# A change to a kernel

A Trainium2 kernel in raw Bass. Each change is traced through the code before it is run; then its result is given, and at the end why.

## The inputs

From the reference program:

~~~python
D_MODEL = 1024
BATCH = 1
SEQ = 256
DEPTH = 2
N_MIXERS = 2
N_RET_LAYERS = (DEPTH + 1) // 2
N_MLA_LAYERS = DEPTH // 2
ROPE_BASE = 10000.0
NORM_EPS = 1e-6
RET_HEADS = 4
RET_QK_DIM = D_MODEL // RET_HEADS
RET_V_DIM = 2 * RET_QK_DIM
RET_WIDTH = RET_HEADS * RET_V_DIM
RET_CHUNK = 128
MLA_HEADS = 16
MLA_NOPE = 128
MLA_ROPE = 64
MLA_V = 128
Q_LORA = 3 * D_MODEL // 4
KV_LORA = D_MODEL // 4
MLA_WIDTH = MLA_HEADS * MLA_V
Q_BLOCK = 128
PLE_DIM = 256
DEPTH_2 = 1
CONV_CH = D_MODEL // 2
CONV_K = 31
CONV_GROUPS = 8
POOL_CH = D_MODEL // 2
POOL_WINDOWS = (2, 4, 8, 16)
N_POOL_GROUPS = len(POOL_WINDOWS)
POOL_GROUP_CH = POOL_CH // N_POOL_GROUPS
POOL_GROUP_OUT = D_MODEL // N_POOL_GROUPS
N_BRANCH = 2
COL_A_VAL = CONV_CH
COL_A_GATE = 2 * CONV_CH
COL_POOL = 2 * CONV_CH + POOL_CH
COL_GATE_A = COL_POOL + D_MODEL
IN_COLS = COL_POOL + N_BRANCH * D_MODEL
D_FF = ((8 * D_MODEL // 3 + 127) // 128) * 128
FFN_K = 3
ALPHA = (2.0 * DEPTH_2) ** 0.25
LN_EPS = 1e-5
def setup_inputs(seed=0):
    out = dict(first_inputs(seed))
    for name, value in second_inputs(seed + 1).items():
        if name != "x":
            out[name + "_2"] = value
    return out
def setup_inputs(seed=0):
    import zlib
    import numpy as np
    out = dict(_drawn_inputs(seed))
    spreads = {}
    factors = {'post_norm_g': 2.781,
     'ret_gn_g': 3.234,
     'mla_q_norm_g': 5.723,
     'mla_kv_norm_g': 3.746,
     'b_ada_2': 8.0,
     'w_dw_a_2': 3.903,
     'b_dw_a_2': 8.0,
     'ln_a_g_2': 35.102,
     'ln_a_b_2': 64.0,
     'w_pw_a_2': 3.651,
     'pool_scale_2': 64.0,
     'ln1_b_2': 2.856,
     'b_dw_f_2': 27.409,
     'ln2_b_2': 2.832}
    for name, (base, spread) in spreads.items():
        noise = np.random.default_rng([zlib.crc32(name.encode()), seed]).standard_normal(out[name].shape)
        drawn = base * np.exp(spread * noise) if base else spread * noise
        out[name] = __import__('jax').numpy.asarray(drawn.astype(out[name].dtype))
    for name, factor in factors.items():
        out[name] = (out[name] * factor).astype(out[name].dtype)
    return out
~~~

## The kernel

This version passes the check below. Parts that the changes do not touch are left out, as marked.

~~~python
from contextlib import ExitStack
import numpy as np
import concourse.bass as bass
from concourse import mybir
F32 = mybir.dt.float32
F32R = mybir.dt.float32r
I32 = mybir.dt.int32
ALU = mybir.AluOpType
AX_X = mybir.AxisListType.X
ACT = mybir.ActivationFunctionType
P = 128
T = 256
D = 1024
DT = D // P
RING = 4
# ... lines 16 to 21 left out
WINDOWS = (2, 4, 8, 16)
# ... lines 23 to 47 left out
B_WA = B_PG1 + 8
B_WP = B_WA + 8
B_WG = B_WP + 4
B_POOL = B_WG + 16
# ... lines 52 to 54 left out
B_DN = B_UP + 2 * FF_TILES
B_END = B_DN + FF_TILES
SPARE = {B_HEAD + 4: 0, B_PG0 + 4: 2, B_PG0 + 5: 3, B_PG0 + 6: 4, B_PG0 + 7: 5, B_WA + 4: 0, B_WA + 5: 1, B_UP + 4: 0, B_UP + 5: 1}
def row_block(b):
    if b < B_RO:
        return b % 12 in range(4, 8)
    if B_GRP <= b < B_MO:
# ... lines 62 to 67 stand in the diff
    return 16 * sum(SPARE[x] == SPARE[b] and x <= b for x in SPARE)
A_HEAD = 0
A_MG = A_HEAD + 2 * RET_HEADS
A_GRP = A_MG + 2
A_WP = A_GRP + 24
A_WG = A_WP + 2
A_UP = A_WG + 8
# ... lines 75 to 85 left out
def program(nc, x_in, pre_in, p_in, pos_in, cols_in, rows_in, mask_in, tri_in, cnt_in, ident_in, ada_in, c_row, g_rows, w, out):
    ctx = ExitStack()
    with ctx:
# ... lines 89 to 92 left out
        raw = sb("raw", [P, RING, 1024])
        whi = sb("whi", [P, RING, 1024 + SLOT_PAD], F32R)
        wlo = sb("wlo", [P, RING, 1024 + SLOT_PAD], F32R)
# ... lines 96 to 99 left out
        H = sb("H", [P, DT, 2, T], F32R)
        Y = sb("Y", [P, FF_TILES, 2, T], F32R)
        S = sb("S", [P, 4, 2, T], F32R)
        Hh, Hl = H[:, :, 0, :], H[:, :, 1, :]
        Yh, Yl = Y[:, :, 0, :], Y[:, :, 1, :]
        Sh, Sl = S[:, :, 0, :], S[:, :, 1, :]
        Z = sb("Z", [P, DT, T])
        G = sb("G", [P, 16, T])
# ... lines 108 to 116 left out
        ones = sb("ones", [P, P])
# ... lines 118 to 121 left out
        SGT = sb("SGT", [P, 2, 512])
# ... lines 123 to 131 left out
        mhalf = sb("mhalf", [P, 2])
        rs = sb("rs", [P, 2, 2])
        bst = sb("bst", [P, 2, 12])
        mv = sb("mv", [P, 2, 2])
        def flat(a):
            return a.rearrange("p a t -> p (a t)")
        WT = flat(Z[:]).rearrange("p (t d) -> p t d", t=2)
        ROW_A, ROW_B, ROW_C, ROW_D = (flat(G[:, 4 * n:4 * n + 4, :]) for n in range(4))
        ROW_G1, ROW_G2 = flat(maskd[:]), flat(TAB[:])
        SQ = WK[:, 8:16, :]
        Q, K = WK[:, 0:2, :], WK[:, 2:4, :]
        V = WK[:, 4:8, :].rearrange("p a t -> p (a t)").rearrange("p (t v) -> p t v", t=2)
        AT = WK[:, 16:18, :].rearrange("p a t -> p (a t)")
        TA = WK[:, 12:14, :]
        TB = WK[:, 14:16, :]
        SG = G[:, 0:4, :]
        YF = G[:, 4:8, :]
        KR = WK[:, 17, :]
        SHQ = shuf[:].rearrange("p (a t) -> p a t", a=2)
        QN, KN = WK[:, 0:4, :], WK[:, 8:12, :]
        QR = WK[:, 12:14, :]
        SM = WK[:, 14:17, :].rearrange("p a t -> p (a t)").rearrange("p (s n) -> p s n", s=2)
        PT = Z[:, 0:3, :].rearrange("p a t -> p (a t)").rearrange("p (s n) -> p s n", s=2)
        YG = Z[:, 4:8, :]
        TC = SGT
# ... lines 157 to 161 left out
        PO = crow[:].rearrange("p (c t) -> p c t", c=4)
# ... lines 163 to 166 left out
        posi, posf = WK[:, 0, :].bitcast(I32), G[:, 12, :]
        rk, rt = WK[:, 16:18, :], WK[:, 4:6, :]
        mk, mt, mp = G[:, 8:10, :], G[:, 10:12, :], G[:, 14:16, :]
# ... lines 170 to 172 left out
        M0, M1, M2, M3 = bank[4:8]
        CT = PB[2][:].rearrange("p (c t) -> p c t", c=4)
        raw_loaded = [sem(f"raw_loaded{s}") for s in range(RING)]
        lo_done, hi_done, pe_done = sem("lo_done"), sem("hi_done"), sem("pe_done")
        act_free, dve_free = sem("act_free"), sem("dve_free")
# ... lines 178 to 189 left out
        sq_ready, stat_ready, root_done, rstd_ready = sem("sq_ready"), sem("stat_ready"), sem("root_done"), sem("rstd_ready")
        mean_psum, centred, t_ready = sem("mean_psum"), sem("centred"), sem("t_ready")
        conv_sum = sem("conv_sum")
# ... lines 193 to 213 left out
        pool_step, pooled, pooled_hi, pooled_ready = sem("pool_step"), sem("pooled"), sem("pooled_hi"), sem("pooled_ready")
# ... lines 215 to 225 left out
        def pair(a, t):
            return a[:, 2 * t:2 * t + 2, :]
        def wide(b):
            return b.rearrange("p (a t) -> p a t", a=2)
        def parts_of(b, n=1024):
            if b in KEPT:
                k = KEPT.index(b)
                a = Y[:, 4 * k:4 * k + 4, :, :].rearrange("p k c t -> p (k c t)")
                return a[:, 0:n], a[:, 1024:1024 + n]
            o = 0 if row_block(b) else STRIP_AT
            return whi[:, b % RING, o:o + n], wlo[:, b % RING, o:o + n]
# ... lines 237 to 240 left out
        def block_in(b, n):
            return spare_in(SPARE[b])[:, 0:n] if b in SPARE else raw[:, b % RING, 0:n]
# ... lines 243 to 248 left out
        def f32(a):
            return a.bitcast(F32)
# ... lines 251 to 258 left out
        def _(sp):
            def load(base, src, n, per=0, i=0):
                s = base % RING
                sp.wait_ge(lo_done, base + 1 + per * i)
                sp.dma_start(raw[:, s, 0:n], src).then_inc(raw_loaded[s], 16)
# ... lines 264 to 268 left out
            def load_some(base, name, j0, j1):
                blocks, n = w[name], w[name].shape[2]
                for j in range(j0, j1):
                    load(base + j, blocks[j], n)
            def load_spare(b, src):
                sp.dma_start(spare_in(SPARE[b]), src).then_inc(spare_loaded[SPARE[b]], 16)
# ... lines 275 to 278 left out
            def load_plain_loop(base, name, count, per):
                with sp.Fori(0, count) as i:
                    for j in range(per):
                        sp.wait_ge(pe_done, base + j + 1 + per * i)
                        load(base + j, w[name][bass.ds(per * i + j, 1)].rearrange("b p n -> p (b n)"), 1024, per, i)
            def load_all(base, name):
                load_some(base, name, 0, w[name].shape[0])
# ... lines 286 to 303 left out
            load_some(B_RO, "ret_out", 0, 12)
# ... lines 305 to 307 left out
            load_some(B_RO, "ret_out", 12, 16)
            load_all(B_PJ0, "proj0")
            load_some(B_PG0, "ple_gate0", 0, 2)
            load_spare(B_PG0 + 4, w["ple_gate0"][4])
            load_spare(B_PG0 + 5, w["ple_gate0"][5])
            load_some(B_PG0, "ple_gate0", 2, 4)
# ... lines 314 to 325 left out
            def load_group(o, i, gates):
# ... lines 327 to 332 left out
                for j in range(gates):
                    load(B_GRP + 12 * o + 8 + j, one("mla_gate", 4 * i + 4 * o + 2 + j), 1024, 12, i)
            with sp.Fori(0, 3) as i:
                load_group(0, i, 4)
            load_group(3, 0, 2)
            load_some(B_MO, "mla_out", 0, 8)
            sp.wait_ge(mo_gated, MLA_HEADS + 1)
            load_row(ROW_A, R_POST1, row_a)
            load_some(B_MO, "mla_out", 8, 16)
            load_all(B_PJ1, "proj1")
            load_some(B_PG1, "ple_gate1", 0, 4)
            store_gate(1)
            load_some(B_PG1, "ple_gate1", 4, 8)
            load_gate(1, ROW_G2, row_g2)
            load_some(B_WA, "conv_in", 0, 4)
            sp.wait_ge(ada_used, 2 + 48)
            load_spare(B_WA + 4, w["conv_in"][4])
            load_spare(B_WA + 5, w["conv_in"][5])
# ... lines 351 to 358 stand in the diff
            sp.wait_ge(merged_t, 4)
            load_row(ROW_A, R_LN1G, row_a)
            load_row(ROW_B, R_LN1B, row_b)
            load_some(B_UP, "up", 0, 4)
            sp.wait_ge(lo_done, RING + B_WA + 6)
            load_spare(B_UP + 4, w["up"][4])
            load_spare(B_UP + 5, w["up"][5])
# ... lines 366 to 369 left out
            load_all(B_DN, "down")
            finish(sp)
        @block.tensor
        def _(pe):
            mm = nc.tensor.matmul
            def products(base, parts, per=0, i=0, before=(), done=1):
                s = base % RING
                pe.wait_ge(lo_done, base + RING + 1 + per * i)
                for n, (t, a, o, start, stop) in enumerate(parts):
# ... lines 379 to 381 left out
                    mm(o, whi[:, s, c], a[:, 0, :], start=start, stop=False)
                    mm(o, whi[:, s, c], a[:, 1, :], start=False, stop=False)
                    last = mm(o, wlo[:, s, c], a[:, 0, :], start=False, stop=stop)
                if done:
                    last.then_inc(pe_done, 1)
            def plain_strip(base, o, t, before=(), done=1):
                s = base % RING
                pe.wait_ge(raw_loaded[s], raw_count(base))
                for k in range(8):
# ... lines 391 to 393 left out
                    last = mm(o[:, tok(t)], raw[:, s, c], WT[:, t, c], start=(k == 0), stop=(k == 7))
                if t == 1:
                    last.then_inc(pe_done, done)
            def plain_strips(one, two, t, before):
                for base, _ in (one, two):
                    pe.wait_ge(raw_loaded[base % RING], raw_count(base))
                for k in range(8):
                    pe.wait_ge(*before[k])
                    c = slice(k * P, k * P + P)
                    last = mm(one[1][:, tok(t)], raw[:, one[0] % RING, c], WT[:, t, c], start=(k == 0), stop=(k == 7))
                    mm(two[1][:, tok(t)], raw[:, two[0] % RING, c], WT[:, t, c], start=(k == 0), stop=(k == 7))
                if t == 1:
                    last.then_inc(pe_done, 1)
            def plain_tokens(base, o, per=0, i=0):
                s = base % RING
                pe.wait_ge(raw_loaded[s], raw_count(base) + 16 * (per // RING) * i)
                for k in range(8):
                    c = slice(k * P, k * P + P)
                    last = mm(o.rearrange("p (t m) -> p t m", t=2), raw[:, s, c], WT[:, :, c], start=(k == 0), stop=(k == 7))
                last.then_inc(pe_done, 1)
            def strip(base, o, a, per=0, i=0, before=()):
                products(base, [(k, a[:, k, :, :], o, k == 0, k == 7) for k in range(8)], per, i, before)
            def free_a(k, per=0, i=0):
                pe.wait_ge(act_free, k + 1 + per * i)
                return GA[k % 2]
# ... lines 419 to 421 left out
            def halves(b):
                return b[:, 0:T], b[:, T:2 * T]
            def h_waits(u):
                return [(turn_lo, 2 * u + 3)] + [None] * 3 + [(turn_lo, 2 * u + 4)]
            def loaded(base):
                pe.wait_ge(lo_done, base + RING + 1)
            def row_products(base, o, t, a, k0, start, stop, ks=(0, 1)):
                hi, lo = parts_of(base)
                for k in ks:
                    c = slice(512 * k, 512 * k + 512)
                    mm(o, a[:, k0 + k, 0, tok(t)], hi[:, c], start=start and k == 0, stop=False)
                    mm(o, a[:, k0 + k, 0, tok(t)], lo[:, c], start=False, stop=False)
                    last = mm(o, a[:, k0 + k, 1, tok(t)], hi[:, c], start=False, stop=stop and k == 1)
                return last
            def half(n, t, h):
                return PB[n + t][:, 512 * h:512 * h + 512]
            def token_pass(base, t, h, a, j0, n, before=(), flip=0):
                for j in range(j0, n):
# ... lines 440 to 444 left out
                    last = row_products(b, half(2, t, h ^ flip), t, a, 2 * j, j == 0, j == n - 1)
                    if t == 1:
                        last.then_inc(pe_done, 1)
                if t == 0:
                    last.then_inc(tok_done, 1)
# ... lines 450 to 457 left out
            def hold(b, n):
                for _ in range(n):
                    mm(b[:, 0:P], ones[:], ones[:], start=True, stop=True)
            def turn_tile(u, t, src, b, qs=(0, 1)):
                for q in qs:
                    pe.wait_ge(wt_ready, 2 * (u + t) + q + 1)
                    for k in range(4):
                        last = nc.tensor.transpose(b[:, 512 * q + P * k:512 * q + P * k + P],
                                                   src[:, t, 512 * q + P * k:512 * q + P * k + P], ident[:])
                    last.then_inc(turned_psum, 1)
            def tile_waits(u, t):
                return [(turn_lo, 2 * (u + t) + 1), None, (turn_lo, 2 * (u + t) + 2)]
            def conv_mean():
                pe.wait_ge(conv_sum, 2)
                mm(M2[:, 0:T], ones[:], CS[:, 0, :], start=True, stop=True).then_inc(mean_psum, 1)
            def conv_squares():
                pe.wait_ge(conv_sum, 3)
                for k in range(2):
                    last = mm(M3[:, 0:T], ones[:], SQ[:, k, :], start=(k == 0), stop=(k == 1))
                last.then_inc(stat_ready, 1)
            def out_part(base, y0, flip, j0, j1):
                both_tokens(base, 0, Y, 8, j1, [(y_ready, y0 + j // 2 + 1) if j % 2 == 0 else None for j in range(8)], flip, j0)
            def out_product(base, y0, flip=0, free=None, j0=0):
                out_part(base, y0, flip, j0, 8)
                if free is not None:
                    pe.wait_ge(*free)
                both_tokens(base, 1, Y, 8, 4, (), flip)
                token_pass(base, 0, 1, Y, 4, 8, (), flip)
                token_pass(base, 1, 1, Y, 4, 8, (), flip)
# ... lines 487 to 492 left out
            def gate_rows(base, u, h):
                token_pass(base, 0, h, H, 0, 4, tile_waits(u, 0))
                token_pass(base, 1, h, H, 0, 4, tile_waits(u, 1))
            def strips_a(base, a, count, v=None):
                with pe.Fori(0, count) as i:
                    for j in range(4):
                        if j % 2 == 0:
                            b = free_a(a + j // 2, 2, i)
                        strip(base + j, halves(b)[j % 2], H, 4, i, h_waits(v) if v is not None and j == 0 else ())
            def strips_d(base, d, count, v):
                with pe.Fori(0, count) as i:
                    for j in range(4):
                        if j % 2 == 0:
                            b = free_d(d + j // 2, 2, i)
                        strip(base + j, halves(b)[j % 2], H, 4, i, h_waits(v) if j == 0 else ())
# ... lines 508 to 512 left out
            first = halves(free_d(V_HEAD))
# ... lines 514 to 518 left out
            strip(B_HEAD + 2, halves(b)[0], H, before=h_waits(U_PRE0))
            strip(B_HEAD + 3, halves(b)[1], H)
            def head_strips(n0, i):
                for j in range(4):
                    if j % 2 == 0:
                        b = free_d(V_HEAD + 2 * n0 + j // 2, 2, i)
                    strip(B_HEAD + 12 * n0 + j, halves(b)[j % 2], H, 12, i)
            def head_rest(n0, i):
                pe.wait_ge(groot, i + n0 + 1)
                for j in range(4):
                    base = B_HEAD + 12 * n0 + 4 + j
                    s = base % RING
                    pe.wait_ge(lo_done, base + RING + 1 + 12 * i)
                    for k in range(2):
                        kk = 2 * j + k
                        c = slice(512 * k, 512 * k + 512)
                        for t, o in ((0, M0), (1, M1)):
# ... lines 536 to 538 left out
                            last = mm(o, Hl[:, kk, tt], whi[:, s, c], start=False, stop=(kk == 7))
                    last.then_inc(pe_done, 1)
# ... lines 541 to 544 left out
                for d in range(2):
                    last = mm(M2[:, T:T + P], K[:, d, P:T], Q[:, d, P:T], start=(d == 0), stop=(d == 1))
                last.then_inc(at_ready, 1)
# ... lines 548 to 552 left out
                for t in range(4):
# ... lines 554 to 556 left out
                    last = mm(o[:, P:T], V[:, 1, c], AT[:, T:T + P], start=False, stop=True)
                    if t % 2 == 1:
                        last.then_inc(o_ready, 1)
# ... lines 560 to 563 left out
                mm(GA[0][:, 0:T], ones[:], SQ[:, 0, :], start=True, stop=True).then_inc(gstat, 1)
# ... lines 565 to 571 left out
            pe.wait_ge(act_free, A_MG + 2)
            projection(B_PJ0, 0)
            turn_tile(U_PLE0, 1, X, PB[3])
            token_pass(B_PG0, 0, 0, H, 0, 4, tile_waits(U_PLE0, 0))
            token_pass(B_PG0, 0, 1, H, 0, 4)
            token_pass(B_PG0, 1, 0, H, 0, 4, tile_waits(U_PLE0, 1))
            for j in range(4):
                if j == 2:
                    turn_tile(U_PRE1, 0, WT, PB[0])
                row_products(B_PG0 + 4 + j, half(2, 1, 1), 1, H, 2 * j, j == 0, j == 3).then_inc(pe_done, 1)
# ... lines 582 to 590 left out
            row_products(B_MIN + 3, half(2, 0, 0), 0, H, 6, False, True, (1,)).then_inc(tok_done, 1)
            turn_tile(U_PRE1, 1, WT, PB[1], (1,))
            token_pass(B_MIN, 1, 0, H, 0, 4, tile_waits(U_PRE1, 1))
# ... lines 594 to 601 left out
            def group(o, i, gates):
# ... lines 603 to 609 left out
                pe.wait_ge(act_free, at(A_GRP + 1, 6))
# ... lines 611 to 613 left out
                pe.wait_ge(lo_done, base + 1 + RING + 1 + 12 * i)
                for k in range(2):
                    c = slice(512 * k, 512 * k + 512)
                    for t, v in ((0, M0), (1, M1)):
# ... lines 618 to 620 left out
                        last = mm(v, Sl[:, 2 + k, tt], whi[:, s, c], start=False, stop=(k == 1))
                last.then_inc(pe_done, 1)
# ... lines 623 to 625 left out
                def gate_strip(j, k0=0, k1=8):
                    if k1 - k0 < 8:
                        if k0 == 0:
                            pe.wait_ge(act_free, at(A_GRP + 5 + j, 6))
                        products(base + 8 + j, [(k, H[:, k, :, :], halves(GA[j])[0], k == 0, k == 7) for k in range(k0, k1)],
                                 done=int(k1 == 8))
                    elif gates == 4:
                        if j % 2 == 0:
                            pe.wait_ge(act_free, at(A_GRP + 5 + j // 2, 6))
                        strip(base + 8 + j, halves(GA[j // 2])[j % 2], H, 12, i)
                    elif j < gates:
                        pe.wait_ge(act_free, at(A_GRP + 5 + j, 6))
                        strip(base + 8 + j, halves(GA[j])[0], H, 12, i)
                def scores(h0):
# ... lines 640 to 652 left out
                    for h in (h0, h0 + 1):
                        mm(GD[h % 2][:, second], QN[:, h, P:T], KN[:, h, 0:T], start=False, stop=True).then_inc(s_psum, 1)
# ... lines 655 to 662 left out
                def values(h):
# ... lines 664 to 669 left out
                    mm(b[:, P:T], V[:, 1, c], PT[:, h % 2, T:T + P], start=False, stop=True).then_inc(mo_psum, 1)
# ... lines 671 to 673 left out
                pe.wait_ge(act_free, at(A_GRP + 3, 6))
                latent_strip(4, GA[0][:, 0:T])
                latent_strip(5, GA[0][:, T:2 * T])
                pe.wait_ge(act_free, at(A_GRP + 4, 6))
                latent_strip(6, GA[1][:, 0:T])
                pe.wait_ge(qr_ready, at(4, 2))
                pe.wait_ge(act_free, at(A_GRP + 5, 6))
# ... lines 681 to 684 left out
                pe.wait_ge(act_free, at(A_GRP + 6, 6))
# ... lines 686 to 708 left out
            with pe.Fori(0, 3) as i:
# ... lines 710 to 713 left out
            pe.wait_ge(act_free, A_WP + 2)
# ... lines 715 to 719 left out
            first = halves(free_d(V_WA))
            plain_strip(B_WA, first[0], 0, [(shifted_a, k + 1) for k in range(8)])
            plain_strip(B_WA + 1, first[1], 0)
            turn_tile(U_LNA, 1, WT, PB[3])
            third = halves(free_d(V_WA + 1))[0]
            plain_strip(B_WA + 2, third, 0)
            plain_strip(B_WA, first[0], 1, [(shifted_a, k + 9) for k in range(4)] + [(shifted_d, k + 1) for k in range(4)])
            plain_strip(B_WA + 1, first[1], 1)
            plain_strip(B_WA + 2, third, 1)
            for j in range(3, 8):
                if j % 2 == 0:
                    b = free_d(V_WA + j // 2)
                else:
                    b = GD[j // 2 % 2]
                strip(B_WA + j, halves(b)[j % 2], H, before=h_waits(U_LNA) if j == 3 else ())
# ... lines 735 to 756 stand in the diff
            products(B_POOL, [(n, S[:, n // 2, :, :], halves(bank[2 + n // 2])[n % 2], True, True)
                              for n in range(8)])
            for j in range(4):
                if j < 2:
                    pe.wait_ge(act_free, A_UP + 1 + j)
                else:
                    pe.wait_ge(dve_free, V_POOL + 2 + j - 1)
                b = bank[j]
                products(B_PW + j, [(4 * n + k, Y[:, k, :, :], halves(b)[n], k == 0, k == 3)
                                    for n in range(2) for k in range(4)],
                         before=((conv_ready, 1), None, (conv_ready, 2)) if j == 0 else ())
            both_tokens(B_WO, 0, H, 4, 4, [(merged_lo, j + 1) for j in range(4)])
            token_pass(B_WO, 0, 1, H, 0, 4)
            token_pass(B_WO, 1, 1, H, 0, 4)
            hold(GA[0], 14)
            turn_tile(U_LNB, 0, WT, PB[2])
            up = [halves(free_a(A_UP + j // 2))[j % 2] for j in range(4)]
# ... lines 774 to 787 left out
        def _(act):
            activation = nc.scalar.activation
            def split(base, n=1024, per=0, i=0):
                b = base + AHEAD
                if b >= B_END:
                    return
                s = b % RING
                if b in SPARE:
                    act.wait_ge(spare_loaded[SPARE[b]], spare_count(b))
                else:
                    act.wait_ge(raw_loaded[s], raw_count(b) + 16 * (per // RING) * i)
                if b not in KEPT:
                    act.wait_ge(pe_done, used_first(b) + per * i)
                activation(parts_of(b + (per * i if isinstance(i, int) else 0), n)[0], block_in(b, n), ACT.Copy).then_inc(hi_done, 1)
            def used(base, per=0, i=0):
                act.wait_ge(pe_done, base + RING + 1 + per * i)
# ... lines 804 to 813 left out
            def square_sum(src, o, total):
                sums[0] += 1
                activation(o, src, ACT.Square, accum_out=total).then_inc(row_sq, 1)
            def row_root_of(t, src, size, offset):
                activation(rts[:, t, 0:1], src, ACT.Sqrt, bias=offset, scale=1.0 / size).then_inc(act_root, 1)
# ... lines 819 to 840 left out
            def part_hi(t, q, done, n):
                zt = WT[:, t, :].rearrange("p (k m) -> p k m", k=8)
                act.wait_ge(done, n)
                activation(H[:, 4 * q:4 * q + 4, 0, tok(t)], zt[:, 4 * q:4 * q + 4, :], ACT.Copy).then_inc(turn_hi, 1)
            def skip_split(n):
                activation(warm[:, 15:16], ones[:, 0:1], ACT.Copy).then_inc(hi_done, n)
# ... lines 847 to 874 left out
            def sigmoid(n, h, t, x0):
                if n >= 2:
                    act.wait_ge(x_ready, x0 + n - 1)
                activation(SGT[:, n % 2, :], PB[2 + t][:, 512 * h:512 * h + 512], ACT.Sigmoid).then_inc(sig_ready, 1)
# ... lines 879 to 914 left out
            def p_hi(layer):
                act.wait_ge(in_p, 16 * layer + 16)
                activation(Sh[:, 0:2, :], praw[:], ACT.Copy).then_inc(ph_ready, 1)
            def evac(base, f, dst, func, per=0, i=0):
                used(base, per, i)
                activation(dst, wide(GA[f % 2]), func).then_inc(act_free, 1)
# ... lines 921 to 958 left out
            act.wait_ge(lo_done, RING + B_HEAD + 5)
            def head(i, more):
                load_ada(0, 4, i)
                load_ada(1, 4, i)
                for j in range(3, 12):
# ... lines 964 to 966 left out
                    if j == 8:
                        used(B_HEAD + 7, 12, i)
                        activation(V[:, 0, :], M0, ACT.Copy).then_inc(v_ready, 1)
                        activation(V[:, 1, :], M1, ACT.Copy).then_inc(v_ready, 1)
                    if j == 10:
                        evac(B_HEAD + 9, 0, SG[:, 0:2, :], ACT.Silu, 12, i)
                        for f, b in ((0, M3), (1, M2)):
                            act.wait_ge(o_ready, 2 * i + f + 1)
                            activation(pair(SQ, f), wide(b), ACT.Square).then_inc(gsq, 1)
# ... lines 976 to 982 left out
                activation(dyn(Yh, 4 * i, 4), YF, ACT.Copy).then_inc(yh_ready, 1)
# ... lines 984 to 1043 left out
            def gate_evac_one(base, f, g, per=0, i=0):
                used(base, per, i)
                activation(dyn(G, g, 1), GA[f][:, 0:T].unsqueeze(1), ACT.Silu).then_inc(act_free, 1)
# ... lines 1047 to 1049 left out
            act.wait_ge(lo_done, RING + B_PG0 + 8)
            def group(o, i, gates):
# ... lines 1052 to 1061 left out
                def turned(h):
                    act.wait_ge(t_psum, at(h + 1, 4))
                    b = GD[h % 2] if o == 3 and h >= 2 else (M3, M1)[h % 2]
                    activation(PT[:, h % 2, :], b[:, 0:P + T], ACT.Copy).then_inc(pt_ready, 1)
                for j in range(8 + gates):
# ... lines 1067 to 1073 left out
                    if j == 2:
                        used(base + 1, 12, i)
                        activation(V[:, 0, :], M0, ACT.Copy).then_inc(mv_ready, 1)
                        activation(V[:, 1, :], M1, ACT.Copy).then_inc(mv_ready, 1)
# ... lines 1078 to 1089 left out
                    if j == 11:
                        evac(base + 9, 0, dyn(G, 4 * i + 4 * o + 2, 2), ACT.Silu, 12, i)
                        turned(2)
                        turned(3)
                if gates == 4:
                    evac(base + 11, 1, dyn(G, 4 * i + 4 * o + 4, 2), ACT.Silu, 12, i)
# ... lines 1096 to 1105 left out
                activation(dyn(Yh, 4 * i + 4 * o, 4), YG, ACT.Copy).then_inc(yh_ready, 1)
            with act.Fori(0, 3) as i:
# ... lines 1108 to 1119 left out
            def value_gate(n):
                act.wait_ge(dve_free, V_WA + 2 + n // 2 * 2)
                used(B_WA + 2 * n + 1)
                activation(SGT[:, n % 2, 0:T], GD[n % 2][:, T:2 * T], ACT.Sigmoid).then_inc(sgt_ready, 1)
            split(B_WA)
            value_gate(0)
            split(B_WA + 1)
            split(B_WA + 2)
            value_gate(1)
            split(B_WA + 3)
            split(B_WA + 4)
# ... lines 1131 to 1154 stand in the diff
            table(ACT.Sqrt)
            split(B_WG + 12)
            split(B_WG + 13)
            act.wait_ge(stat_ready, 1)
            activation(root[:], M3[:, 0:T], ACT.Sqrt, bias=col("ln_eps"), scale=1.0 / (4 * P)).then_inc(root_done, 1)
            table(ACT.Silu)
            split(B_WG + 14)
            for t in range(4):
                if t % 2 == 0:
                    act.wait_ge(t_ready, t // 2 + 1)
                activation(Z[:, t, :], Z[:, t, :], ACT.Silu, bias=col("lnab", t), scale=col("lnag", t)).then_inc(act_conv, 1)
                if t % 2 == 1:
                    act.wait_ge(act_conv, t + 1)
                    activation(pair(Yh, t // 2), pair(Z, t // 2), ACT.Copy).then_inc(convh_ready, 1)
            split(B_WG + 15)
            evac(B_WG + 13, 0, pair(G, 6), ACT.Sigmoid)
            split(B_POOL)
            evac(B_WG + 15, 1, pair(G, 7), ACT.Sigmoid)
            def merged_high(p):
                act.wait_ge(merged_t, p + 1)
                activation(pair(Hh, p), pair(Z, p), ACT.Copy).then_inc(merged_hi, 1)
# ... lines 1176 to 1198 left out
            skip_split(4)
# ... lines 1200 to 1205 left out
            def hidden_hi(n, k):
                act.wait_ge(f_ready, n)
                activation(dyn(Yh, k, 2), FF, ACT.Copy).then_inc(fh_ready, 1)
            def up_pass(o, i):
                def conv_start(f):
# ... lines 1211 to 1215 left out
                    activation(UPAD[:, 2 * f:2 * f + 2, 2:2 + T], wide(GA[f]), ACT.Copy).then_inc(act_free, 1)
# ... lines 1217 to 1244 left out
        def _(dve):
# ... lines 1246 to 1248 left out
            def split(base, n=1024, per=0, i=0):
                b = base + AHEAD
                if b >= B_END:
                    return
                hi, lo = parts_of(b + (per * i if isinstance(i, int) else 0), n)
                dve.wait_ge(hi_done, b + 1 + per * i)
                tt(lo, block_in(b, n), f32(hi), ALU.subtract).then_inc(lo_done, 1)
            def used(base, per=0, i=0):
                dve.wait_ge(pe_done, base + RING + 1 + per * i)
# ... lines 1258 to 1264 left out
            def mod_add(x, k, n, per, i):
# ... lines 1266 to 1270 left out
                tt(at, macc[:, 0:n], bias, ALU.add).then_inc(mod_done, 1)
            def rope(b, ta, tb, cos, dst, tmp_n, free_sem, free_n, ready, ready_n, per=(0, 0, 0), i=0, frees=1):
# ... lines 1273 to 1276 left out
                tt(dst[:, 0, :], ta[:, 0, :], tb[:, 1, :], ALU.subtract).then_inc(ready, 1)
                tt(dst[:, 1, :], tb[:, 0, :], ta[:, 1, :], ALU.add).then_inc(ready, 1)
# ... lines 1279 to 1293 left out
            def post_rows(n, t, row):
                inverse_of(n, t)
                step(stt(WT[:, t, :], PB[2 + t][:], rs[:, t, 0:1], row, ALU.mult, ALU.mult))
                for h in range(2):
                    c = slice(512 * h, 512 * h + 512)
                    tt(X[:, t, c], X[:, t, c], WT[:, t, c], ALU.add).then_inc(wt_ready, 1)
# ... lines 1300 to 1309 left out
            def update(n, h, t, x0):
# ... lines 1311 to 1313 left out
                tt(X[:, t, c], X[:, t, c], SGT[:, n % 2, :], ALU.add).then_inc(x_ready, 1)
# ... lines 1315 to 1318 left out
            def centred_rows(n, t, on_act=False):
# ... lines 1320 to 1323 left out
                for h in range(2):
                    c = slice(512 * h, 512 * h + 512)
                    ts(WT[:, t, c], X[:, t, c], mv[:, t, 0:1], rs[:, t, 0:1], ALU.subtract, ALU.mult).then_inc(wt_ready, 1)
            def shift_quad(u, t, b, gain, offset):
                zt = WT[:, t, :].rearrange("p (k m) -> p k m", k=8)
                dve.wait_ge(turned_psum, 2 * (u + t) + 2)
                for k in range(4, 8):
                    ts(zt[:, k, :], b[:, P * k:P * k + P], mod[:, gain + k:gain + k + 1],
                       mod[:, offset + k:offset + k + 1], ALU.mult, ALU.add).then_inc(shifted_d, 1)
            def skip_split(n):
                nc.vector.memset(prime[:, 0:1], 0.0).then_inc(lo_done, n)
            def shifted_lo(u, t):
                zt = WT[:, t, :].rearrange("p (k m) -> p k m", k=8)
                for q in range(2):
                    c = slice(4 * q, 4 * q + 4)
                    dve.wait_ge(turn_hi, 2 * (u + t) + q + 1)
                    tt(H[:, c, 1, tok(t)], zt[:, c, :], f32(H[:, c, 0, tok(t)]), ALU.subtract).then_inc(turn_lo, 1)
# ... lines 1341 to 1391 left out
            def p_lo(layer):
                dve.wait_ge(ph_ready, layer + 1)
                tt(S[:, 0:2, 1, :], praw[:], f32(S[:, 0:2, 0, :]), ALU.subtract).then_inc(p_ready, 1)
            nc.vector.memset(prime[:, 0:1], 0.0).then_inc(pe_done, RING)
            nc.vector.memset(prime[:, 1:2], 0.0).then_inc(lo_done, RING)
            nc.vector.memset(prime[:, 2:3], 0.0).then_inc(act_free, 2)
# ... lines 1398 to 1404 left out
            nc.vector.memset(ones[:], 1.0).then_inc(const_ready, 1)
# ... lines 1406 to 1424 left out
            def chained(op):
                trig[0] += 1
                op.then_inc(trig_step, 1)
                dve.wait_ge(trig_step, trig[0])
# ... lines 1429 to 1442 left out
            def head(i, more):
# ... lines 1444 to 1448 left out
                for j in range(3, 12):
# ... lines 1450 to 1466 left out
                    if j == 10:
                        mod_add(4, 0, 4, 4, i)
                        dve.wait_ge(act_free, A_HEAD + 3 + 2 * i)
# ... lines 1470 to 1473 left out
                        tt(pair(SQ, 0), pair(SQ, 0), pair(SQ, 1), ALU.add).then_inc(gsum, 1)
                        dve.wait_ge(gsum, 2 * i + 1)
                        tt(SQ[:, 0, :], SQ[:, 0, :], SQ[:, 1, :], ALU.add).then_inc(gsum, 1)
                dve.wait_ge(act_free, A_HEAD + 4 + 2 * i)
# ... lines 1478 to 1488 left out
                tt(dyn(Yl, 4 * i, 4), YF, f32(dyn(Yh, 4 * i, 4)), ALU.subtract).then_inc(y_ready, 1)
# ... lines 1490 to 1552 left out
            tt(KR, TC[:, 0, 0:T], TC[:, 1, 0:T], ALU.add).then_inc(qr_ready, 2)
            dve.wait_ge(qr_ready, 2)
            split(B_MG + 1)
            def group(o, i, gates):
# ... lines 1557 to 1559 left out
                def masked(h):
# ... lines 1561 to 1564 left out
                    tt(SM[:, s, :], GD[s][:, 0:P + T], tri[:], ALU.add).then_inc(s_masked, 1)
# ... lines 1566 to 1581 left out
                for j in range(8 + gates):
# ... lines 1583 to 1590 left out
                    if j == 4:
# ... lines 1592 to 1599 left out
                        tt(QR, ta, tb, ALU.add).then_inc(qr_ready, 2)
# ... lines 1601 to 1627 left out
                dve.wait_ge(act_free, at(A_GRP + 2 + (5 if gates == 4 else 6), 6))
# ... lines 1629 to 1632 left out
                tt(dyn(Yl, 4 * i + 4 * o, 4), YG, f32(dyn(Yh, 4 * i + 4 * o, 4)), ALU.subtract).then_inc(y_ready, 1)
# ... lines 1634 to 1637 left out
            for g in (1, 4):
                ts(mod[:, 8 * g:8 * g + 8], mod[:, 8 * g:8 * g + 8], 1.0, None, ALU.add).then_inc(mod_one, 1)
# ... lines 1640 to 1646 left out
            skip_split(3)
# ... lines 1648 to 1654 left out
            def gated_value(n):
                dve.wait_ge(sgt_ready, n + 1)
                tt(CI[:, n:n + 1, 30:30 + T], GD[n % 2][:, 0:T].unsqueeze(1), SGT[:, n % 2:n % 2 + 1, 0:T],
                   ALU.mult).then_inc(dve_free, 1)
            def taps(c, ks, i=0, per=0):
                for k in ks:
                    x = CI[:, c, bass.ds(k + per * i, T)]
                    w_tap = dcol("dwa", CONV_K * c + k + per * i)
                    if per == 0 and k == 0:
                        dve.wait_ge(dve_free, V_WA + c + 3)
                        ts(CT[:, c, :], x, w_tap, col("bdwa", c), ALU.mult, ALU.add).then_inc(conv_tap[c], 1)
                    else:
                        dve.wait_ge(conv_tap[c], k + per * i)
                        total = CO if per == 0 and k == CONV_K - 1 else CT
                        stt(total[:, c, :], x, w_tap, CT[:, c, :], ALU.mult, ALU.add).then_inc(conv_tap[c], 1)
            split(B_WA)
            gated_value(0)
            taps(0, (0,))
            split(B_WA + 1)
            split(B_WA + 2)
# ... lines 1675 to 1678 left out
            split(B_WA + 3)
            split(B_WA + 4)
            taps(0, (5, 6))
            taps(1, (1, 2))
            split(B_WA + 5)
            gated_value(2)
            for k in range(2):
                taps(0, (7 + k,))
# ... lines 1687 to 1693 stand in the diff
                if k == 9:
                    taps(2, (2,))
            gated_value(3)
            taps(3, (0, 1, 2))
            with dve.Fori(0, 6) as i:
                for k in range(4):
                    if k < 3:
                        taps(0, (10 + k,), i, 3)
                        taps(1, (10 + k,), i, 3)
                    taps(2, (3 + k,), i, 4)
# ... lines 1704 to 1711 stand in the diff
                taps(3, (27 + k,))
            for c in range(4):
                dve.wait_ge(conv_tap[c], CONV_K)
# ... lines 1715 to 1723 stand in the diff
                    op = stt(G[:, 8 + n, :], bank[2 + n // 2][:, T * (n % 2):T * (n % 2) + T], col("ps", n),
                             G[:, 8 + n, :], ALU.mult, ALU.mult)
                    if n % 2 == 1:
                        op.then_inc(dve_free, 1)
# ... lines 1728 to 1746 stand in the diff
                tt(pair(Yl, p), pair(Z, p), f32(pair(Yh, p)), ALU.subtract).then_inc(conv_ready, 1)
            split(B_WG + 15)
            split(B_POOL)
            def merge(p, n):
                used(B_PW + p)
                tt(pair(Z, p), wide(bank[p]), pair(G, p), ALU.mult).then_inc(dve_free, 1)
                dve.wait_ge(dve_free, V_POOL + 2 + n)
                tt(pair(Z, p), pair(Z, p), pair(G, 4 + p), ALU.add).then_inc(merged_t, 1)
            def merged_low(p):
                dve.wait_ge(merged_hi, p + 1)
                tt(pair(Hl, p), pair(Z, p), f32(pair(Hh, p)), ALU.subtract).then_inc(merged_lo, 1)
            dve.wait_ge(act_free, A_UP + 1)
# ... lines 1759 to 1766 left out
            dve.wait_ge(act_free, A_UP + 2)
# ... lines 1768 to 1780 left out
            def residual(t, h):
                c = slice(512 * h, 512 * h + 512)
                gated_half(t, h, ROW_G1)
                step(stt(X[:, t, c], X[:, t, c], ALPHA, WT[:, t, c], ALU.mult, ALU.add))
# ... lines 1785 to 1788 left out
            def first_norm(n, t):
# ... lines 1790 to 1793 left out
                step(stt(X[:, t, :], X[:, t, :], mv[:, t, 0:1], ROW_A, ALU.subtract, ALU.mult))
# ... lines 1795 to 1818 left out
            def hidden_lo(n, k):
                dve.wait_ge(fh_ready, n)
                tt(dyn(Yl, k, 2), FF, f32(dyn(Yh, k, 2)), ALU.subtract).then_inc(fl_ready, 1)
            def up_pass(o, i):
                def older_taps(f):
                    for k in (1, 0):
                        for n in range(2):
                            c = 2 * f + n
                            if k == 1:
                                dve.wait_ge(cv0, 4 * i + 4 * o + c + 1)
                                if n == 0:
                                    dve.wait_ge(act_free, A_UP + f + 3 + 2 * i + 2 * o)
                            else:
                                dve.wait_ge(cv_step, 8 * i + 8 * o + 4 * f + n + 1)
                            stt(CV[:, c, :], UPAD[:, c, k:k + T], dcol("dwf", 4 * i + 4 * o + c + 44 * k), CV[:, c, :],
                                ALU.mult, ALU.add).then_inc(cv_step, 1)
# ... lines 1835 to 1862 left out
            def last_norm(n, t):
                variance(t)
                inverse_of(n, t)
                for part, c0, c1 in OUT_PARTS:
                    if part == t:
                        c = slice(c0, c1)
                        step(stt(X[:, t, c], X[:, t, c], mv[:, t, 0:1], ROW_C[:, c], ALU.subtract, ALU.mult))
                        stt(X[:, t, c], X[:, t, c], rs[:, t, 0:1], ROW_D[:, c], ALU.mult, ALU.add).then_inc(final, 1)
# ... lines 1871 to 1879 left out
        def _(pool):
            step = [0]
            def chained(op):
                step[0] += 1
                op.then_inc(pool_step, 1)
                pool.wait_ge(pool_step, step[0])
# ... lines 1886 to 1889 left out
            gts, gtt = nc.gpsimd.tensor_scalar, nc.gpsimd.tensor_tensor
# ... lines 1891 to 1895 left out
            def row_root_of(t, n=1):
                gtt(rs[:, t, 0:n], ve[:, t, 0:n], mhalf[:, 0:n], ALU.pow).then_inc(row_root, 1)
            def first_half(n, t):
                pool.wait_ge(row_sq, n)
                gts(ve[:, t, 1:2], ssq[:, t, 0:1], 1.0 / D, RMS_EPS, ALU.mult, ALU.add).then_inc(pow_step, 1)
                pows[0] += 1
            def root_of_halves(n, t):
                pool.wait_ge(row_sq, n)
                pool.wait_ge(pow_step, pows[0])
                row_step(gts(ve[:, t, 0:1], ssq[:, t, 1:2], 1.0 / D, ve[:, t, 1:2], ALU.mult, ALU.add))
                row_root_of(t)
            def root_of_latents(n, t):
                pool.wait_ge(row_sq, n)
                row_step(gts(ve[:, t, 0:1], ssq[:, t, 0:1], 1.0 / (Q_TILES * P), RMS_EPS, ALU.mult, ALU.add))
                row_step(gts(ve[:, t, 1:2], ssq[:, t, 1:2], 1.0 / (KV_TILES * P), RMS_EPS, ALU.mult, ALU.add))
                row_root_of(t, 2)
            def root_of_variance(n, t, eps):
                pool.wait_ge(row_var, n)
                row_step(gts(ve[:, t, 0:1], mv[:, t, 1:2], eps, None, ALU.add))
# ... lines 1915 to 1919 left out
            for n in range(2):
                angle(gts(mt[:, n, :], posf, col("invf_mla"), None, ALU.mult))
            angle(gts(mk[:, 0, :], mt[:, 0, :], 1.0 / TWO_PI, 0.25, ALU.mult, ALU.add))
            angle(gts(mk[:, 1, :], mt[:, 1, :], 1.0 / TWO_PI, None, ALU.mult))
            angle(gts(mk, mk, ROUND, None, ALU.add))
            angle(gts(mk, mk, ROUND, None, ALU.subtract))
            for c in TURN:
                angle(gts(mp, mk, -c, None, ALU.mult))
                angle(gtt(mt, mt, mp, ALU.add))
            angle(gts(mt[:, 0, :], mt[:, 0, :], float(np.float32(np.pi / 2)), None, ALU.add))
            gts(mt, mt, PI_IN, -PI_IN, ALU.min, ALU.max).then_inc(mla_arg, 1)
            step[0] = 0
            first_half(7, 0)
            root_of_halves(8, 0)
            first_half(9, 1)
            root_of_halves(10, 1)
            root_of_latents(12, 0)
            root_of_latents(14, 1)
            root_of_variance(1, 0, LN_EPS)
            root_of_variance(2, 1, LN_EPS)
# ... lines 1940 to 1957 stand in the diff
    return a.reshape(a.shape[0] // P, P, a.shape[1] // P, P)
def _strips(a, kts=None):
    t = _tiles(a)
    return t.transpose(2, 1, 0, 3).reshape(t.shape[2], P, -1)
def _short(a, per):
    t = _strips(a)
    return t.reshape(-1, per, P, t.shape[2]).transpose(0, 2, 1, 3).reshape(-1, P, per * t.shape[2])
# ... lines 1965 to 2007 left out
        "gates": _strips(w2[:, 1536:]),
# ... lines 2009 to 2050 left out
~~~

## The check

Each version is built for the chip and then run in the instruction-level simulator with its race detector on. The run must end, and the outputs must be finite and agree with the reference within bounds. A version can fail by a data race, a semaphore race, a deadlock, NaN or inf, wrong values, a read of memory that it has not written, or a refusal by the build. The simulator fills memory that was never written with NaN and refuses most reads of bytes that still belong to an earlier tile.

## Change 1, to the kernel above

~~~diff
--- before.py
+++ after.py
@@ -62,6 +62,7 @@
         return (b - B_GRP) % 12 == 1
     return b < B_MIN + 8 or B_MO <= b < B_WA or B_WO <= b < B_UP or b >= B_DN + 5
 KEPT = [B_PG0 + 4 + j for j in range(4)]
+GIVEN = [B_WP + 2 + j for j in range(14)]
 def raw_count(b):
     return 16 * (b // RING + 1 - sum(x % RING == b % RING and x <= b for x in SPARE))
 def spare_count(b):
@@ -351,8 +352,7 @@
             load_plain(B_WA, "conv_in", 6, 7)
             load_some(B_WA, "conv_in", 7, 8)
             load_all(B_WP, "pool_in")
-            load_plain_loop(B_WG, "gates", 3, 4)
-            load_some(B_WG, "gates", 12, 16)
+            load_all(B_WG, "gates")
             load_all(B_POOL, "pool_w")
             load_all(B_PW, "pw")
             load_all(B_WO, "mix")
@@ -735,22 +735,14 @@
             for j in range(4):
                 if j % 2 == 0:
                     b = free_a(A_WP + j // 2)
-                if j < 2:
-                    strip(B_WP + j, halves(b)[j % 2], H)
-                else:
-                    plain_tokens(B_WP + j, halves(b)[j % 2])
-            with pe.Fori(0, 2) as i:
-                for j in range(4):
-                    if j % 2 == 0:
-                        b = free_a(A_WG + j // 2, 2, i)
-                    plain_tokens(B_WG + j, halves(b)[j % 2], 4, i)
-            for j in range(8, 16):
+                strip(B_WP + j, halves(b)[j % 2], H)
+            for j in range(16):
                 if j % 2 == 0:
                     b = free_a(A_WG + j // 2)
                 strip(B_WG + j, halves(b)[j % 2], H)
-                if j == 10:
+                if j == 13:
                     conv_mean()
-                if j == 12:
+                if j == 14:
                     conv_squares()
             pe.wait_ge(pooled_ready, 1)
             pe.wait_ge(dve_free, V_POOL + 2)
@@ -1131,24 +1123,21 @@
             split(B_WA + 5)
             value_gate(2)
             split(B_WA + 6)
-            skip_split(10)
+            split(B_WA + 7)
             value_gate(3)
             act.wait_ge(pads, 1)
+            split(B_WP)
+            split(B_WP + 1)
             evac(B_WP + 1, 0, U[:, 0:2, 16:16 + T], ACT.Copy)
+            split(B_WP + 2)
+            split(B_WP + 3)
             evac(B_WP + 3, 1, U[:, 2:4, 16:16 + T], ACT.Copy)
-            for n in range(3):
+            for n in range(6):
+                split(B_WG + 2 * n)
+                split(B_WG + 2 * n + 1)
                 evac(B_WG + 2 * n + 1, n, pair(G, n), ACT.Sigmoid)
             act.wait_ge(pooled, 4)
             activation(Sh, PO, ACT.Copy).then_inc(pooled_hi, 1)
-            split(B_WG + 5)
-            split(B_WG + 6)
-            evac(B_WG + 7, 1, pair(G, 3), ACT.Sigmoid)
-            split(B_WG + 7)
-            split(B_WG + 8)
-            evac(B_WG + 9, 0, pair(G, 4), ACT.Sigmoid)
-            for j in range(9, 12):
-                split(B_WG + j)
-            evac(B_WG + 11, 1, pair(G, 5), ACT.Sigmoid)
             for p in range(2):
                 act.wait_ge(centred, p + 1)
                 activation(pair(SQ, p), pair(Z, p), ACT.Square).then_inc(sq_ready, 1)
@@ -1687,7 +1676,6 @@
                 taps(1, (3 + k,))
                 taps(2, (k,))
             split(B_WA + 6)
-            skip_split(10)
             taps(0, (9,))
             for k in range(5, 10):
                 taps(1, (k,))
@@ -1704,8 +1692,6 @@
                     taps(3, (3 + k,), i, 4)
             for k in range(4):
                 if k < 3:
-                    split(B_WG + 5 + k)
-                if k < 3:
                     taps(0, (28 + k,))
                     taps(1, (28 + k,))
                 taps(2, (27 + k,))
@@ -1715,9 +1701,8 @@
             tt(CS, pair(CO, 0), pair(CO, 1), ALU.add).then_inc(conv_sum, 1)
             dve.wait_ge(conv_sum, 1)
             tt(CS[:, 0, :], CS[:, 0, :], CS[:, 1, :], ALU.add).then_inc(conv_sum, 1)
-            split(B_WG + 8)
+            dve.wait_ge(lo_done, RING + GIVEN[-1] + 1)
             split(B_WG + 9)
-            split(B_WG + 10)
             def pool_branch(tiles):
                 used(B_POOL)
                 for n in tiles:
@@ -1728,19 +1713,20 @@
             dve.wait_ge(mean_psum, 1)
             for p in range(2):
                 stt(pair(Z, p), over(M2[:, 0:T], 2), -1.0 / (4 * P), pair(CO, p), ALU.mult, ALU.add).then_inc(centred, 1)
-            split(B_WG + 11)
+            split(B_WG + 10)
             dve.wait_ge(sq_ready, 2)
             tt(pair(SQ, 0), pair(SQ, 0), pair(SQ, 1), ALU.add).then_inc(conv_sum, 1)
             dve.wait_ge(pooled_hi, 1)
             tt(Sl, PO, f32(Sh), ALU.subtract).then_inc(pooled_ready, 1)
-            split(B_WG + 12)
-            split(B_WG + 13)
+            split(B_WG + 11)
             dve.wait_ge(centred, 2)
             dve.wait_ge(root_done, 1)
             nc.vector.reciprocal(rstd[:], root[:]).then_inc(rstd_ready, 1)
             dve.wait_ge(rstd_ready, 1)
             for p in range(2):
                 tt(pair(Z, p), pair(Z, p), over(rstd[:], 2), ALU.mult).then_inc(t_ready, 1)
+            split(B_WG + 12)
+            split(B_WG + 13)
             split(B_WG + 14)
             for p in range(2):
                 dve.wait_ge(convh_ready, p + 1)
@@ -1940,18 +1926,31 @@
             pool.wait_ge(dve_free, V_WA + 3)
             nc.gpsimd.memset(U[:, :, 0:16], 0.0).then_inc(pads, 1)
             pool.wait_ge(pads, 1)
-            pool.wait_ge(act_free, A_WP + 2 + 2)
-            for g, window in enumerate(WINDOWS):
+            def low_part(b):
+                hi, lo = parts_of(b)
+                pool.wait_ge(hi_done, b + 1)
+                gtt(lo, block_in(b, 1024), f32(hi), ALU.subtract).then_inc(lo_done, 1)
+            def window_mean(g):
                 src, shift, n = U[:, g, :], 1, 0
-                while shift < window:
+                while shift < WINDOWS[g]:
                     lo = 2 * shift - 1
                     dst = W1[:, n % 2, :]
                     chained(gtt(dst[:, lo:16 + T], src[:, lo:16 + T], src[:, lo - shift:16 + T - shift], ALU.add))
                     src, shift, n = dst, 2 * shift, n + 1
                 chained(gtt(src[:, 16:32], src[:, 16:32], cnt[:, g, :], ALU.mult))
-                chained(gts(src[:, 16:16 + T], src[:, 16:16 + T], 1.0 / window, None, ALU.mult))
+                chained(gts(src[:, 16:16 + T], src[:, 16:16 + T], 1.0 / WINDOWS[g], None, ALU.mult))
                 gtt(PO[:, g, :], src[:, 16:16 + T], U[:, g, 16:16 + T], ALU.subtract).then_inc(pooled, 1)
                 pool.wait_ge(pooled, g + 1)
+            pool.wait_ge(lo_done, RING + GIVEN[0])
+            for n, b in enumerate(GIVEN):
+                low_part(b)
+                if n == 4:
+                    pool.wait_ge(act_free, A_WP + 2 + 2)
+                    window_mean(0)
+                if n == 8:
+                    window_mean(1)
+            window_mean(2)
+            window_mean(3)
 def _features(a):
     return np.ascontiguousarray(a.T.reshape(-1, P, a.shape[0]).transpose(1, 0, 2))
 def _tiles(a):
~~~

### Trace

1. Hunks in order.
- Header: adds `GIVEN`, the 14 blocks B_WP+2 to B_WP+15. B_WG = B_WP+4, so these are B_WP+2, B_WP+3 and B_WG+0 to B_WG+11.
- SP: the gates load becomes `load_all(B_WG, "gates")`.
- PE: the plain products of pool_in blocks 2 and 3 and of gates 0 to 7 become `strip`. `conv_mean` moves to j == 13 and `conv_squares` to j == 14.
- ACT: `skip_split(10)` goes, real splits come in, and evacuations loop over n = 0..5.
- DVE: `skip_split(10)` goes, and so do the splits at bases B_WG+5 to B_WG+7.
- DVE, after the taps: base B_WG+8 gives way to a wait on `lo_done`, base B_WG+9 stays, and B_WG+10 moves behind the `mean_psum` block.
- DVE, later: B_WG+11 comes after `sq_ready`'s work, and bases 12 and 13 come after `t_ready`.
- Pool: `low_part` subtracts for `GIVEN`, with the window means placed between.

2. The value of AHEAD is in a line left out, so it is derived. Before the change, ten plain blocks were never split: B_WA+10 to B_WA+19 (B_WP = B_WA+8, B_WG = B_WA+12). DVE's last base before `skip_split(10)` was B_WA+6, and the next was B_WG+5. The first gate used through `strip` was B_WG+8, so B_WG+5+AHEAD = B_WG+8. At the other end B_WA+6+AHEAD must be B_WP+1 = B_WA+9. Both give AHEAD = 3.

3. Does the new bookkeeping agree with 3? Pool waits `lo_done >= RING + GIVEN[0]`, meaning every block through B_WP+1 is done, and that is where DVE's base B_WA+6 ends. DVE then waits `RING + GIVEN[-1] + 1` = RING+B_WG+12, and its `split(B_WG + 9)` produces block B_WG+12. The handover has neither gap nor overlap, and the waits keep the two engines' increments of `lo_done` apart.

4. ACT sequence with AHEAD = 3. Bases B_WA+7, B_WP and B_WP+1 give blocks B_WP+2, B_WP+3 and B_WG+0. Bases B_WP+2 and B_WP+3 give B_WG+1 and B_WG+2. The loop gives B_WG+3+2n and B_WG+4+2n: for n = 0 blocks 3 and 4, for n = 3 blocks 9 and 10, for n = 5 blocks 13 and 14. The later `split(B_WG + 12)` gives 15. No block is missed or repeated.

5. Can ACT and Pool block one another early? The body of `used_first` is not printed. Slot reuse needs block b-4 consumed. Block B_WG+2 needs B_WP+2 consumed, and that needs Pool's `low_part` for n = 0. Its `hi_done` came from ACT base B_WA+7, earlier in ACT's order. After n = 4 Pool waits `act_free >= A_WP + 4`. With the prime of 2 this is evacuation index A_WP+1, `evac(B_WP + 3, 1, ...)`, which needs only Pool's n = 1. This runs through.

6. Middle of the loop: for n = 3 ACT splits block B_WG+9 (needs block 5 consumed) and block 10 (needs block 6). Pool supplies block 6's low part at n = 8, before `window_mean(1)`. `evac(B_WG + 7, 3, ...)` needs block 7, Pool's n = 9, whose high part came in trip 2. Nothing here needs DVE. GA parity holds: A_WG = 36, so index 36+n uses GA[n % 2], as `evac` does.

7. Is Pool's new operand set legal and ordered? It reads raw and `whi` and writes `wlo`, all SBUF; the Trainium skill (GPSIMD Engine Reference) bars that engine from PSUM only. The old `wlo` readers finished before ACT wrote `whi`, through ACT's `pe_done` wait, and `pool.wait_ge(hi_done, b + 1)` carries that order on. Raw is reloaded only after `lo_done >= base + 1`. No race shows there.

8. Last trip: n = 5 splits B_WG+13 (block 9 consumed, raw reload after block 9's low part from Pool n = 11) and B_WG+14 (block 10 consumed). `evac(B_WG + 11, 5, ...)` needs block 11's low part, Pool n = 13. Pool reaches it, so DVE's wait for RING+B_WG+12 is met.

9. Now the moved statistics. DVE in order: wait `lo_done`; `split(B_WG + 9)`, which is block 12; define `pool_branch`; `dve.wait_ge(mean_psum, 1)`; the `centred` operations; `split(B_WG + 10)`, which is block 13. All lines between are printed. At the `mean_psum` wait, `lo_done` = RING + B_WG + 13.

10. Who raises `mean_psum`? Only `conv_mean()`. PE calls it under `if j == 13:`, after `strip(B_WG + j, ...)` of the same trip. `strip` calls `products`, which opens with `pe.wait_ge(lo_done, base + RING + 1 + per * i)` = RING + B_WG + 14 for j = 13. One increment is missing, block 13's, and it stands behind DVE's wait on `mean_psum`. Could Pool supply it? `GIVEN` ends at B_WG+11, and no further `lo_done` increment appears in Pool's part. ACT raises `hi_done`, not `lo_done`.

11. Compare the old order: bases 8, 9 and 10 (blocks 11, 12 and 13) stood before the `mean_psum` wait, and `conv_mean` needed only strip 10. The slack of three blocks is now minus one. With DVE at `mean_psum` and PE at `lo_done`, ACT stops at `act.wait_ge(centred, p + 1)` and SP stops when raw slots are not released. None can free the others.

12. `conv_squares` at j == 14 needs block 14's low part. DVE's `split(B_WG + 11)` gives that before `dve.wait_ge(root_done, 1)`, so that pair would be consistent. Only the mean is short, by one split.

13. Weighing: the handover of low parts to Pool closes through `hi_done` and `lo_done`, and no race or bad value shows on the printed path before the gates. The cycle between PE's strip 13 and DVE's `mean_psum` wait depends on no timing and is met on every schedule. The only unprinted quantity it rests on is AHEAD, which three printed sequences fix at 3. The forecast is a deadlock.

Verdict before the run: it deadlocks (chance of passing: 4 in 100).

### Result

The version deadlocked.

~~~text
DeadlockException: Deadlock detected!
simulate(): machine quiescent with 50 timeline(s) still parked — deadlock:
  core 0 I-3627: parked on SemWait { wait: SyncWait { sync_type: semaphore, id: 104, ant_name: Some("lo_done"), wait_mode: sem_ge_imm, wait_value: Some(187), wait_reg: None }, receive_overhead_ns: 29 }
  core 0 I-3644: parked on Device
~~~

## Why change 1 failed

Another version passed the same check. Against the failing version (the hunks that bear on the fault; 4 others are left out):

~~~diff
--- before.py
+++ after.py
@@ -740,7 +741,7 @@
                 if j % 2 == 0:
                     b = free_a(A_WG + j // 2)
                 strip(B_WG + j, halves(b)[j % 2], H)
-                if j == 13:
+                if j == 12:
                     conv_mean()
                 if j == 14:
                     conv_squares()
~~~

DVE and PE wait on each other in a cycle. After the Pool handover, DVE runs `split(B_WG + 9)`, which with AHEAD = 3 finishes block B_WG+12 and leaves `lo_done` at RING+B_WG+13. It then stops at `dve.wait_ge(mean_psum, 1)`.

`mean_psum` is raised only by `conv_mean()`, now called after strip j == 13. That strip opens with `pe.wait_ge(lo_done, base + RING + 1 + per * i)`, which is RING+B_WG+14. The missing increment is `split(B_WG + 10)`, which stands behind DVE's own wait. `GIVEN` ends at B_WG+11, so Pool cannot supply it.

The message names `lo_done` with `wait_value: Some(187)`. That is likely I-3627 on PE, which would put B_WG at 169. The offsets defining B_WG are partly unprinted, and the only other entry shown, `I-3644: parked on Device`, names no semaphore.

Before the change, bases 8, 9 and 10 stood ahead of the `mean_psum` wait and `conv_mean` followed strip 10, which protected the same lines.

The repair's `if j == 12:` needs only RING+B_WG+13, already reached, so it cures the cycle. The rule comes from the code: an increment must not sit behind a wait that depends on it in the same instruction stream. The Trainium skill (Debugging Trainium Hangs) lists unsatisfiable semaphore waits as a cause of hangs, so a chip would hang too (not run).

The trace in hindsight. The forecast was right. Steps 9 and 10 decided it: `lo_done` stands at RING+B_WG+13 while strip 13 asks for RING+B_WG+14.

The recount agrees: `GIVEN[-1]` is B_WG+11, A_WG is 36, Pool n = 8 is block B_WG+6, and the slack goes from three blocks to minus one.

AHEAD = 3 in step 2 was inferred from printed sequences, because its line is left out; the stop on `lo_done` fits it. Step 5 left the body of `used_first` unseen.

The result shows a deadlock before completion. It does not settle step 7's claim that no race shows for the Pool splits. The passing version ran with the race detector on, but four of its hunks are left out, so whether it keeps those splits unchanged is not shown.

To carry over. When a statistics matmul is moved later among weight strips, or operand splits are moved behind the wait for its result, count the split increments issued before that wait against the value the preceding strip demands.
